# A change to a kernel

A Trainium2 kernel in raw Bass. Each change is traced through the code before it is run; then its result is given, and at the end why.

## The inputs

From the reference program:

~~~python
D_MODEL = 1024
BATCH = 1
SEQ = 512
DEPTH = 2
GRID_W = 64
CTX_LEN = 256
HEAD_DIM = 64
ROPE_BASE = 10000.0
EPS = 1e-6
NEG_INF = -1e30
ATTN_SCALE = HEAD_DIM ** -0.5
Q_BLOCK = 128
CHUNK = 128
A_GROUPS = 4
A_GROUP_DIM = 128
A_WIDTH = A_GROUPS * A_GROUP_DIM
B_HEADS = 4
B_QK_WIDTH = 2 * B_HEADS * HEAD_DIM
B_V_DIM = 2 * HEAD_DIM
B_V_WIDTH = B_HEADS * B_V_DIM
KV_START = 2 * A_WIDTH + B_QK_WIDTH
EVEN_IN = 2 * A_WIDTH + 2 * B_QK_WIDTH + B_V_WIDTH
EVEN_OUT = A_WIDTH + B_V_WIDTH
C_HEADS = 16
C_KV_HEADS = 4
C_GROUP = C_HEADS // C_KV_HEADS
WINDOW = 128
C_Q_WIDTH = C_HEADS * HEAD_DIM
C_KV_WIDTH = C_KV_HEADS * HEAD_DIM
C_IN = C_Q_WIDTH + 2 * C_KV_WIDTH
FFN_HIDDEN = ((8 * D_MODEL + 3 * 256 - 1) // (3 * 256)) * 256
N_EVEN = (DEPTH + 1) // 2
N_ODD = DEPTH // 2
ALPHA = (2 * DEPTH) ** 0.25
BETA = (8 * DEPTH) ** -0.25
LN_EPS = 1e-6
D_FF = ((math.ceil(8 * D_MODEL / 3) + 255) // 256) * 256
RWKV_HEAD = 64
D_A = 3 * D_MODEL // 4
H_A = D_A // RWKV_HEAD
def setup_inputs(seed=0):
    out = dict(first_inputs(seed))
    for name, value in second_inputs(seed + 1).items():
        if name != "x":
            out[name + "_2"] = value
    return out
def setup_inputs(seed=0):
    import zlib
    import numpy as np
    out = dict(_drawn_inputs(seed))
    spreads = {}
    factors = {'norm1_g': 8.0,
     'norm2_g': 6.718,
     'sgu_b': 3.604,
     'diff_lq1': 200.0,
     'diff_lk1': 4.423,
     'diff_lq2': 4.447,
     'diff_subln_g': 8.0,
     'odd_sink': 8.0,
     'final_g': 2.812,
     'ctx_2': 14.806,
     'ada_b_2': 5.44,
     'ev_w2_2': 8.0,
     'ev_a0_2': 8.0,
     'ev_a2_2': 6.339,
     'ev_k_k_2': 170.932,
     'ev_k_a_2': 6.936,
     'ev_r_k_2': 3.054,
     'ev_lnx_g_2': 200.0,
     'ev_lnx_b_2': 200.0,
     'ev_pool_scale_2': 37.187,
     'od_rpb_2': 64.0}
    for name, (base, spread) in spreads.items():
        noise = np.random.default_rng([zlib.crc32(name.encode()), seed]).standard_normal(out[name].shape)
        drawn = base * np.exp(spread * noise) if base else spread * noise
        out[name] = __import__('jax').numpy.asarray(drawn.astype(out[name].dtype))
    for name, factor in factors.items():
        out[name] = (out[name] * factor).astype(out[name].dtype)
    return out
~~~

## The kernel

This version passes the check below. Parts that the changes do not touch are left out, as marked.

~~~python
import math
from contextlib import ExitStack
import concourse.bass as bass
from concourse import mybir
F32 = mybir.dt.float32
F32R = mybir.dt.float32r
ALU = mybir.AluOpType
ACT = mybir.ActivationFunctionType
AX = mybir.AxisListType
P = 128
D = 1024
KC = D // P
# ... lines 13 to 18 left out
HALF = FC // 2
# ... lines 20 to 25 left out
ALPHA = 4 ** 0.25
# ... lines 27 to 62 left out
    def sem(self, name):
        s = self.k.nc.alloc_semaphore(f"{self.name}_{self.k.stage_no}_{name}", num=self.ids.pop(0))
        self.mine.append(s)
        return s
# ... lines 67 to 91 left out
        before = self.base[stage][slot] + sum(1 for e in pattern[:j] if e[0] == slot)
        return slot, before, sum(1 for e in pattern if e[0] == slot)
# ... lines 94 to 124 left out
        slot, before, per = self.count(self.at, j)
# ... lines 126 to 130 left out
        slot, before, per = self.count(self.at, j)
        eng.wait_ge(self.used[slot], per * i + before + 1)
class Split:
    def __init__(self, k, st, slots, width=KC * P):
        self.k, self.slots = k, slots
        self.high = st.sb("high", [P, slots, width], F32R)
        self.low = st.sb("low", [P, slots, width], F32R)
# ... lines 138 to 142 left out
    def write_high(self, act, i, j, base=0):
        feed = self.k.feed
        slot, before, per = feed.count(feed.at, j)
# ... lines 146 to 148 left out
        act.activation(self.high[:, j % self.slots, 0:w], feed.ring[:, slot, 0:w], ACT.Copy).then_inc(self.high_ready, 1)
    def write_low(self, pool, i, j, base=0):
        feed = self.k.feed
        slot, before, per = feed.count(feed.at, j)
        w = feed.plan[feed.at][2][j][1].shape[2]
        pool.wait_ge(self.high_ready, self.entry(i, j, base) + 1)
        pool.tensor_tensor(self.low[:, j % self.slots, 0:w], feed.ring[:, slot, 0:w],
                           self.high[:, j % self.slots, 0:w].bitcast(F32), ALU.subtract).then_inc(feed.used[slot], 1)
    def wait(self, pe, i, j):
        feed = self.k.feed
        slot, before, per = feed.count(feed.at, j)
# ... lines 160 to 168 left out
class VectorProducts:
# ... lines 170 to 173 left out
    def scalar(self, act):
        act.wait_ge(self.zeroed, 1)
        for s, name in enumerate(self.names):
            ins = act.activation(self.vec[:, :, s], col(self.k, name, 0, KC), ACT.Silu)
        ins.then_inc(self.vec_ready, 1)
# ... lines 179 to 202 left out
class SideModulation:
    def __init__(self, k, st, names, groups=6 * D // 512, bank=6, at=0):
# ... lines 205 to 220 left out
    def copy_by_scalar(self, act, group):
# ... lines 222 to 224 left out
        act.activation(self.rows[:, :], self.acc, ACT.Copy).then_inc(self.rows_copied, 1)
# ... lines 226 to 241 left out
def program(nc, io, out):
# ... lines 243 to 246 left out
    with ExitStack() as ctx:
# ... lines 248 to 256 left out
        k.ps = ctx.enter_context(nc.psum_tensor("ps", [P, 8, 512], F32))
# ... lines 258 to 336 left out
class channel_mixer(mixer):
    def __init__(self, k, tokens):
        self.k, self.tokens = k, tokens
    def __enter__(self):
        k = self.k
        self.stack = ExitStack()
        whole, crossed = [P, KC, self.tokens], [P, 3, 4, self.tokens // 2]
# ... lines 344 to 348 left out
        k.hn, k.cross = (highs[0], lows[0]), (highs[1], lows[1])
# ... lines 350 to 363 left out
def weight_plan(io):
# ... lines 365 to 368 left out
    def ffn(g, u, d):
        pairs = d[:, :, 0:(HALF - 1) * P].rearrange("(h q n) p (c w) -> h c q p n w", h=2, q=2, w=2 * P)
        singles = d.rearrange("(h n) p (c w) -> h c p n w", h=2, w=P)
        def down(m):
            if m >= 2 * (PHASES - 1):
                return singles[m - 2 * (PHASES - 1), HALF - 1]
            half, chunks = divmod(m // 2, HALF // 2)
# ... lines 376 to 428 left out
        norm = rms_stream(k, st, TOK, "mixer", 0, bank=5, r=3)
# ... lines 430 to 494 left out
def place_bias(k, sp, c):
    left = GRID_W - 16
    padded = k.padded.rearrange("(h r) c -> h r c", h=16)
    for half in range(2):
        for r in range(8):
            dst = k.bias_table[:, half, r, c, :, :]
            sp.dma_start(dst, padded[:, 7 - r:15 - r, left + 7 - 8 * half - c:left + 39 - 8 * half - c]).then_inc(k.bias_sem, 16)
# ... lines 502 to 505 left out
class StreamSums:
    def __init__(self, k, st, tokens, bank, updated, base, squares=None, per=1):
        self.per = per
        self.k, self.tokens, self.bank, self.updated, self.base, self.sq = k, tokens, bank, updated, base, squares
        self.squared, self.summed = st.sem("stream_squared"), st.sem("stream_summed")
    def scalar(self, act, c):
        act.wait_ge(self.updated, self.base + self.per * (c + 1))
        if c >= len(self.sq):
            act.wait_ge(self.summed, c - len(self.sq) + 1)
        act.activation(self.sq[c % len(self.sq)], self.k.h[:, c, 0:self.tokens], ACT.Square).then_inc(self.squared, 1)
# ... lines 516 to 523 left out
class TokenSums:
# ... lines 525 to 528 left out
        self.high, self.low = st.sb("factor_high", [P, self.q], F32R), st.sb("factor_low", [P, self.q], F32R)
    def build(self, act):
        act.activation(self.pick[:, :, :], self.k.ones[:, :].unsqueeze(1).to_broadcast([P, 4, P]), ACT.Copy, scale=0.0)
        act.drain()
        for i in range(4):
            rows = slice(32 * i, 32 * i + 32)
            ins = act.activation(self.pick[rows, i, :], self.k.ones[rows, :], ACT.Copy, scale=1.0 / 32)
        ins.then_inc(self.picks_ready, 1)
# ... lines 537 to 556 left out
class NormedStream:
    crosses = False
    def __init__(self, k, st, tokens, scale_at, shift_at, gain, offset=None, kept=False, context=False, by_columns=False,
                 squares=None, root_stays=False, rooted=False, bank=6, r=2, vectors=None):
        self.rooted = rooted
        self.k, self.tokens, self.normed = k, tokens, LAT if context else tokens
# ... lines 563 to 567 left out
        self.sq = st.sb("norm_sq", [P, 4, tokens if self.crosses else TOK]) if squares is None else squares
# ... lines 569 to 576 left out
        self.high_ready, self.low_ready, self.low_pool = st.sem("norm_stream_high"), st.sem("norm_stream_low"), st.sem("norm_low_pool")
        self.by_pool = () if by_columns else (2, 4, 6)
# ... lines 579 to 590 left out
    def wait(self, pe, c):
        if c in self.by_pool:
            pe.wait_ge(self.low_pool, self.by_pool.index(c) + 1)
        else:
            pe.wait_ge(self.low_ready, c + 1 - sum(1 for e in self.by_pool if e < c))
    def after_split(self, pool):
        pool.wait_ge(self.split_ready, 1)
    def gpsimd(self, pool, only=None):
        k, n = self.k, self.tokens
        for c in self.by_pool if only is None else (only,):
            pool.wait_ge(self.high_ready, c + 1)
            pool.tensor_tensor(k.hn[1][:, c, 0:n], self.sq[:, c % 4, 0:n], k.hn[0][:, c, 0:n].bitcast(F32),
                               ALU.subtract).then_inc(self.low_pool, 1)
    def tensor(self, pe):
        n = self.normed
        if self.offset is not None:
            pe.wait_ge(self.mean_split, 1)
            self.sums.spread(pe, self.root).then_inc(self.mean_spread, 1)
            for c in range(KC):
                pe.wait_ge(self.squared, c + 1)
                self.sums.add(pe, self.bank, self.sq[:, c % 4, 0:n], c == 0, c == KC - 1).then_inc(self.summed, 1)
        pe.wait_ge(self.split_ready, 1)
        self.sums.spread(pe, self.root).then_inc(self.spread, 1)
    def squares(self, act):
        n = self.normed
        for c in range(KC):
# ... lines 617 to 619 left out
            act.activation(self.sq[:, c % 4, 0:n], self.k.h[:, c, 0:n], ACT.Square).then_inc(self.squared, 1)
# ... lines 621 to 630 left out
    def high(self, act, chunks=range(KC)):
        k = self.k
        for c in chunks:
# ... lines 634 to 636 left out
            for a, b, s in spans(self.tokens):
# ... lines 638 to 643 left out
                for to, part in pieces:
                    ins = act.activation(to, part, ACT.Identity, bias=self.shifts[:, c, s:s + 1])
            if self.by_columns or c in self.by_pool:
                act.drain()
                slot = 2 + c % 2 if self.by_columns else c % 4
                ins = act.activation(k.hn[0][:, c, 0:self.tokens], self.sq[:, slot, 0:self.tokens], ACT.Copy)
            ins.then_inc(self.high_ready, 1)
    def slot(self, c):
        return c % 2 if self.by_columns else c % 4
    def low(self, dve, c):
        k = self.k
        dve.wait_ge(self.high_ready, c + 1)
        if self.by_columns:
            n = self.tokens
            dve.tensor_tensor(k.hn[1][:, c, 0:n], self.sq[:, 2 + c % 2, 0:n], k.hn[0][:, c, 0:n].bitcast(F32),
                              ALU.subtract).then_inc(self.low_ready, 1)
            return
        for a, b, s in spans(self.tokens):
            ins = dve.scalar_tensor_tensor(out=k.hn[1][:, c, a:b], in0=self.sq[:, c % 4, a:b], scalar=self.shifts[:, c, s:s + 1],
                                           in1=k.hn[0][:, c, a:b].bitcast(F32), op0=ALU.add, op1=ALU.subtract)
        ins.then_inc(self.low_ready, 1)
    def scale(self, dve, c):
        if c - 4 in self.by_pool:
            dve.wait_ge(self.low_pool, self.by_pool.index(c - 4) + 1)
        elif c >= 4 and self.by_pool:
            dve.drain()
        for a, b, s in spans(self.tokens):
            dst, src, gain = self.sq[:, self.slot(c), a:b], self.k.h[:, c, a:b], self.gains[:, c, s:s + 1]
            if b > self.normed:
                ins = dve.tensor_scalar(dst, src, gain, None, ALU.mult)
            else:
                ins = dve.scalar_tensor_tensor(out=dst, in0=src, scalar=gain, in1=self.root[:, a:b], op0=ALU.mult, op1=ALU.mult)
        ins.then_inc(self.scaled, 1)
# ... lines 677 to 737 left out
    def keep(self, dve):
# ... lines 739 to 743 left out
        if self.context:
            ins = dve.tensor_scalar(k.h[:, :, n:TOK], k.h[:, :, n:TOK], ALPHA, None, ALU.mult)
        for c in range(KC if self.offset is not None else 0):
            ins = dve.tensor_scalar(k.h[:, c, 0:n], k.h[:, c, 0:n], self.keeps[:, 1, c:c + 1], None, ALU.add)
        ins.then_inc(self.keep_done, 1)
        dve.drain()
def rms_stream(k, st, tokens, which, layer, kind=NormedStream, **more):
    scale_at, shift_at, gain = (1, 0, "norm1") if which == "mixer" else (4, 3, "norm2")
    return kind(k, st, tokens, scale_at, shift_at, col(k, gain, layer * KC, KC), **more)
def layer_stream(k, st, tokens, which, n, kind=NormedStream, **more):
# ... lines 754 to 758 left out
        for low in range(2):
# ... lines 760 to 781 left out
def layer_norm(k, tokens, which, bank):
    with ExitStack() as k.tmp, Stage(k, "layernorm") as st:
        sums = TokenSums(k, st, tokens)
        sq = st.sb("sq", [P, 4, TOK])
# ... lines 786 to 794 left out
        def _(pe):
            pe.wait_ge(mean_split, 1)
            sums.spread(pe, mean).then_inc(mean_spread, 1)
            for c in range(KC):
                pe.wait_ge(squared, c + 1)
                sums.add(pe, 1, sq[:, c % 4, 0:tokens], c == 0, c == KC - 1).then_inc(summed, 1)
# ... lines 801 to 803 left out
        def _(act):
            sums.build(act)
            for c in range(KC):
# ... lines 807 to 809 left out
                act.activation(sq[:, c % 4, 0:tokens], k.h[:, c, 0:tokens], ACT.Square).then_inc(squared, 1)
# ... lines 811 to 830 left out
def tile_products(k, pe, i, j, dst, src, tokens, split=None, chunks=range(KC), first=True, last=True, between=None):
# ... lines 832 to 874 left out
def project_out(k, tokens, gate_at, squares, restore=False):
    with ExitStack() as k.tmp, Stage(k, "project") as st:
# ... lines 877 to 880 left out
        sq = st.sb("sq", [P, 2, tokens]) if squares else None
# ... lines 882 to 894 left out
        def _(act):
            split.write_high(act, 0, 0)
            for c in range(KC):
                act.activation(mixed[0][:, c, :], k.mo[:, c, 0:tokens], ACT.Copy).then_inc(high_ready, 1)
# ... lines 899 to 907 left out
        def _(pe):
# ... lines 909 to 916 left out
            for c in range(KC):
# ... lines 918 to 921 left out
                if c:
                    first_tile(c - 1, split.low, mixed[0])
            first_tile(KC - 1, split.low, mixed[0])
# ... lines 925 to 936 left out
        def _(dve):
            split.write_low(dve, 0, 0)
            for c in range(KC):
                dve.wait_ge(high_ready, c + 1)
                dve.tensor_tensor(mixed[1][:, c, :], k.mo[:, c, 0:tokens], mixed[0][:, c, :].bitcast(F32),
                                  ALU.subtract).then_inc(low_ready, 1)
# ... lines 943 to 949 left out
def residual(k, dve, tokens, gate_at, n, r):
    for a, b, s in spans(tokens):
        hs = k.h[:, bass.ds(n, 1), a:b].rearrange("p a t -> p (a t)")
        ins = dve.scalar_tensor_tensor(out=hs, in0=region(k, r)[:, a:b], scalar=k.mod[:, bass.ds(n + gate_at * KC, 1), s],
                                       in1=hs, op0=ALU.mult, op1=ALU.add)
    return ins
# ... lines 956 to 990 left out
PLAIN = 2
PHASES = FC // 2
def pair_chunk(n):
    paired = HALF - 1
    half, chunk = divmod(n, paired) if n < 2 * paired else (n - 2 * paired, paired)
    return HALF * half + chunk
def operand_order():
    order = [(name, n) for n in range(PLAIN) for name in ("a11", "a12", "a21", "a22")]
    order += [("a11", PLAIN), ("a12", PLAIN)]
    for n in range(PLAIN, FC):
# ... lines 1001 to 1003 left out
        order += [("a22", n), ("s4", n)]
        order += [("down", 2 * (n - PLAIN)), ("down", 2 * (n - PLAIN) + 1)]
# ... lines 1006 to 1012 left out
OPERAND_AT = {name: e for e, name in enumerate(OPERANDS)}
PRODUCTS = [(name, n) for name, n in OPERANDS if name != "down" and n >= PLAIN]
PRODUCT_AT = {name: p for p, name in enumerate(PRODUCTS)}
TAKEN_AT = {name: e for e, name in enumerate(name for name in PRODUCTS if name[0] != "a11")}
FEED_TILES = list(dict.fromkeys(operand_tile(name, n) for name, n in OPERANDS))
FEED_AT = {tile: j for j, tile in enumerate(FEED_TILES)}
class CrossedStream(NormedStream):
    crosses = True
    def __init__(self, k, st, tokens, *more, fourth=None, scratch=None, **named):
# ... lines 1022 to 1027 stand in the diff
    def second_half(self):
        return [(max(a, self.half), b, s) for a, b, s in spans(self.tokens)]
    def values(self, name, c):
        h, n = self.half, self.tokens
        if name in ("t1", "t2", "t3"):
            j = int(name[1]) - 1
            return tuple(x[:, j, c, :] for x in self.k.cross)
        row, cols = {"b11": (c, slice(0, h)), "t4": (c, slice(h, n)), "b21": (c + 4, slice(0, h)), "b22": (c + 4, slice(h, n))}[name]
        return tuple(x[:, row, cols] for x in self.k.hn)
    def prepare(self, dve):
        super().prepare(dve)
        dve.drain()
        dve.tensor_tensor(self.step_shifts[:, :, :], self.shifts[:, 4:8, :], self.shifts[:, 0:4, :], ALU.subtract)
        dve.tensor_tensor(self.context_shifts[:, :], self.shifts[:, 0:4, 1], self.shifts[:, 0:4, 0], ALU.subtract)
# ... lines 1042 to 1048 stand in the diff
        dve.drain()
        for a, b, s in self.second_half():
            if s:
                dve.scalar_tensor_tensor(out=t1[:, a - h:b - h], in0=upper[:, a:b], scalar=self.context_shifts[:, c:c + 1],
                                         in1=upper[:, a - h:b - h], op0=ALU.add, op1=ALU.subtract)
            else:
                dve.tensor_tensor(t1[:, a - h:b - h], upper[:, a:b], upper[:, a - h:b - h], ALU.subtract)
        for a, b, s in self.second_half():
            step, op = (self.shifts[:, c, s:s + 1], ALU.subtract) if shifted else (self.step_shifts[:, c, s:s + 1], ALU.add)
# ... lines 1058 to 1082 stand in the diff
        high, low = (x[:, 0:4, self.half:self.tokens] for x in self.k.hn)
        pool.tensor_tensor(low, self.fourth[:, :, :], high.bitcast(F32), ALU.subtract).then_inc(self.fourth_low, 1)
    def keep_scale(self, dve, c):
        k, n = self.k, self.normed
        dve.scalar_tensor_tensor(out=k.h[:, c, 0:n], in0=k.h[:, c, 0:n], scalar=self.keeps[:, 0, c:c + 1],
                                 in1=self.root, op0=ALU.mult, op1=ALU.mult).then_inc(self.keep_scaled, 1)
    def keep_shift(self, act, c):
        k, n = self.k, self.normed
        act.wait_ge(self.keep_scaled, c + 1)
        act.activation(k.h[:, c, 0:n], k.h[:, c, 0:n], ACT.Identity, bias=self.keeps[:, 1, c:c + 1]).then_inc(self.keep_shifted, 1)
class Operands:
    SLOTS = 6
    def __init__(self, k, st):
        self.k = k
        self.high, self.low = (st.sb(name, [P, self.SLOTS, 512], F32R) for name in ("high", "low"))
# ... lines 1098 to 1100 left out
    def raw(self, name, n):
# ... lines 1102 to 1105 left out
        else:
            second = name in ("a12", "a22")
        return self.k.ring[:, slot, 512 * second:512 * second + 512]
    def source(self, name, n):
        return self.sums[:, int(name[1]) - 1, :] if name[0] == "s" else self.raw(name, n)
    def wait_raw(self, eng, name, n):
        slot, before, _ = self.k.feed.count(self.k.feed.at, FEED_AT[operand_tile(name, n)])
        eng.wait_ge(self.k.feed.landed[slot], 16 * (before + 1))
    def write_high(self, act, e):
# ... lines 1115 to 1119 left out
        if name[0] == "s":
            act.wait_ge(self.sums_ready, 4 * (n - PLAIN) + int(name[1]))
        else:
            self.wait_raw(act, name, n)
        act.activation(self.high[:, e % self.SLOTS, :], self.source(name, n), ACT.Copy).then_inc(self.high_ready, 1)
    def write_low(self, pool, e):
# ... lines 1126 to 1128 left out
        pool.tensor_tensor(self.low[:, slot, :], self.source(name, n), self.high[:, slot, :].bitcast(F32), ALU.subtract).then_inc(self.low_ready, 1)
# ... lines 1130 to 1132 left out
        else:
            last = name == "a22" or name == "a12" and n < PLAIN or name == "s4" and n == PLAIN
# ... lines 1135 to 1138 left out
    def add_first_two(self, dve, n):
        self.wait_raw(dve, "a11", n)
        self.wait_raw(dve, "a22", n)
        if n > PLAIN:
            dve.wait_ge(self.low_ready, OPERAND_AT["s3", n - 1] + 1)
        dve.tensor_tensor(self.sums[:, 0, :], self.raw("a21", n), self.raw("a22", n), ALU.add).then_inc(self.sums_ready, 1)
        dve.drain()
        dve.tensor_tensor(self.sums[:, 1, :], self.sums[:, 0, :], self.raw("a11", n), ALU.subtract).then_inc(self.sums_ready, 1)
    def add_last_two(self, dve, n):
        dve.tensor_tensor(self.sums[:, 2, :], self.raw("a11", n), self.raw("a21", n), ALU.subtract).then_inc(self.sums_ready, 1)
        if n > PLAIN:
            dve.wait_ge(self.low_ready, OPERAND_AT["s4", n - 1] + 1)
        dve.drain()
        dve.tensor_tensor(self.sums[:, 3, :], self.raw("a12", n), self.sums[:, 1, :], ALU.subtract).then_inc(self.sums_ready, 1)
# ... lines 1153 to 1159 left out
    def wait_product(self, eng, name, n):
        eng.wait_ge(self.products, OPERAND_AT[name, n] + 1)
def feed_forward(k, tokens, gate_at, squares, stream, next_c=None, next_bias=None):
    feed, side = k.feed, k.side
    H = tokens // 2
    UNITS = 2 if tokens == TOK else 1
    PER = KC * UNITS
    with ExitStack() as k.tmp, Stage(k, "feed") as st:
        operands, table = Operands(k, st), st.sb("table", [P, 1])
# ... lines 1169 to 1172 left out
        with ExitStack() as front:
            rest = k.tmp
            with ExitStack() as k.tmp:
                fourth = st.sb("norm_fourth", [P, 4, H])
            k.tmp = front
            norm = stream(st, vectors=vectors, fourth=fourth, scratch=upper[:, :])
# ... lines 1179 to 1192 left out
        def hidden(n, low):
            return hid[:, (n + 1) % 3, low, :]
# ... lines 1195 to 1200 left out
        def later_banks(n):
            return (6,) if norm.kept and n == PLAIN else (4, 5, 6)
# ... lines 1203 to 1254 left out
        def _(pe):
# ... lines 1256 to 1259 left out
            def opening():
# ... lines 1261 to 1269 left out
                for b, names in ((0, ("a11", "a12")), (2, ("a21", "a22"))):
                    for part, name in enumerate(names):
                        slot = OPERAND_AT[name, 0] % operands.SLOTS
                        for j in range(4):
                            c = 4 * part + j
                            norm.wait(pe, c)
                            for half in range(2):
                                mm = pe.matmul(k.ps[:, b + half, 0:H], operands.high[:, slot, P * j:P * j + P],
                                               k.hn[1][:, c, H * half:H * half + H], start=False, stop=c == KC - 1)
                        mm.then_inc(operands.products, 1)
                side_pair(1)
            def plain(n):
                for b, names in ((0, ("a11", "a12")), (2, ("a21", "a22"))):
                    pe.wait_ge(multiplied if b else gated, n)
                    for part, name in enumerate(names):
                        slot = operands.wait(pe, OPERAND_AT[name, n])
                        for j in range(4):
                            c, cols = 4 * part + j, slice(P * j, P * j + P)
                            high, low = operands.high[:, slot, cols], operands.low[:, slot, cols]
                            for half in range(2):
                                dst, at = k.ps[:, b + half, 0:H], slice(H * half, H * half + H)
                                pe.matmul(dst, high, k.hn[0][:, c, at], start=c == 0, stop=False)
                                pe.matmul(dst, high, k.hn[1][:, c, at], start=False, stop=False)
                                mm = pe.matmul(dst, low, k.hn[0][:, c, at], start=False, stop=c == KC - 1)
                        mm.then_inc(operands.products, 1)
                    side_pair(2 * n + b // 2)
            def product(name, n, values):
                p = PRODUCT_AT[name, n]
                if p < 4:
                    pe.wait_ge(gated if p < 2 else multiplied, PLAIN)
                else:
                    before, m = PRODUCTS[p - 4]
                    if name in ("s2", "s1") and n > PLAIN:
                        pe.wait_ge(y_free, PER // 2 * (n - 1 - PLAIN) + last_unit(n - 1, 0 if name == "s2" else 1) + 1)
                    elif before == "a11":
                        pe.wait_ge(s1_ready, m - PLAIN + 1)
# ... lines 1306 to 1309 left out
                for c in range(4):
                    cols = slice(c * P, (c + 1) * P)
                    high, low = operands.high[:, slot, cols], operands.low[:, slot, cols]
# ... lines 1313 to 1315 left out
                    mm = pe.matmul(dst, low, vh, start=False, stop=c == 3)
                mm.then_inc(operands.products, 1)
            def unit_products(phase, u, chunks):
                t, a, b = unit_columns(u)
                dst = unit_bank(phase, u, b - a)
                for i in chunks:
                    entry, at = down_operand(phase, t, i)
                    slot = operands.wait(pe, OPERAND_AT["down", entry])
                    high, low = operands.high[:, slot, at:at + P], operands.low[:, slot, at:at + P]
# ... lines 1325 to 1327 left out
                    mm = pe.matmul(dst, low, values[0], start=False, stop=i == 1)
# ... lines 1329 to 1332 left out
            def down(phase, units):
# ... lines 1334 to 1337 left out
                else:
                    n = PLAIN + 2 * phase + (1 if units[0] else 0)
                    if n < FC - 1:
                        pe.wait_ge(s1_ready, n - PLAIN + 2)
                    wait_taken(pe, *(("a12", n + 1) if n < FC - 1 else ("s3", n)))
                    if n > PLAIN:
                        pe.wait_ge(y_free, PER // 2 * (n - PLAIN))
# ... lines 1345 to 1365 left out
            for n in range(1, PLAIN):
                plain(n)
            product("a11", PLAIN, "b11")
            product("a12", PLAIN, "b21")
            pe.wait_ge(norm.cross_low, 4)
            for n in range(PLAIN, FC):
                product("s2", n, "t2")
                product("s1", n, "t1")
                product("s3", n, "t3")
# ... lines 1375 to 1378 left out
                if n == PLAIN:
                    pe.wait_ge(norm.fourth_low, 1)
                product("a22", n, "t4")
                product("s4", n, "b22")
                if n == (PLAIN + 1 if norm.kept else PLAIN):
# ... lines 1384 to 1389 left out
        def _(act):
            def following(name, n):
                operands.write_high(act, OPERAND_AT[name, n] + operands.SLOTS)
            def plain_gate(n):
                operands.wait_product(act, "a12", n)
                act.activation(halves(gate(n)), k.ps[:, 0:2, 0:H], ACT.Silu).then_inc(gated, 1)
            def first_copy(n):
                operands.wait_product(act, "a11", n)
                if n > PLAIN:
                    wait_taken(act, "s2", n - 1)
                act.activation(s1[:, :], bank("a11", n), ACT.Copy).then_inc(s1_ready, 1)
                following("a11", n)
                following("a12", n)
# ... lines 1403 to 1409 stand in the diff
                    operands.wait_product(act, "down", 4 * ((n - 3) // 2) + 3)
                act.activation(hidden(n, 0), gate(n), ACT.Copy).then_inc(hid_high_ready, 1)
            def keep_some(n, part):
                if norm.kept and n < PLAIN + 2:
                    norm.keep_shift(act, 4 * (n - PLAIN) + part)
            def side_tiles(m):
                for tile in range(2 * m, 2 * m + 2) if next_c else ():
                    side.issue(act, side.at, 0, only=tile)
            operands.write_high(act, 0)
            operands.write_high(act, 1)
# ... lines 1420 to 1425 left out
            side_tiles(1)
            following("a11", 0)
            plain_gate(0)
            following("a12", 0)
            following("a21", 0)
            norm.high_cross(act, 0)
            following("a22", 0)
            side_tiles(2)
            norm.high_cross(act, 1)
            following("a11", 1)
            following("a12", 1)
            side_tiles(3)
# ... lines 1438 to 1450 stand in the diff
                following("s1", n)
                keep_some(n, 0)
                following("s3", n)
                keep_some(n, 1)
                if n < FC - 1:
                    first_copy(n + 1)
                    side_tiles(3 + n)
                keep_some(n, 2)
                following("a22", n)
                following("s4", n)
# ... lines 1461 to 1463 left out
                for j in range(2):
                    following("down", 2 * (n - PLAIN) + j)
            put_hidden(FC - 1)
# ... lines 1467 to 1471 left out
        def _(dve):
            def lower_left(n):
                operands.wait_product(dve, "a12", n)
                dve.wait_ge(s1_ready, n - PLAIN + 1)
                dve.tensor_tensor(gate(n)[:, 0:H], s1[:, :], bank("a12", n), ALU.add).then_inc(taken, 1)
            def plain_multiply(n):
                operands.wait_product(dve, "a22", n)
                dve.wait_ge(gated, n + 1)
                g = halves(gate(n))
                dve.tensor_tensor(g, g, k.ps[:, 2:4, 0:H], ALU.mult).then_inc(multiplied, 1)
            def residual_unit(phase, u):
# ... lines 1483 to 1487 left out
                for lo, hi, s in spans(tokens):
                    lo, hi = max(a, lo), min(b, hi)
                    if lo < hi:
                        hs = k.h[:, t, lo:hi]
                        ins = dve.scalar_tensor_tensor(out=hs, in0=src[:, lo - a:hi - a], scalar=k.mod[:, t + gate_at * KC, s:s + 1],
                                                       in1=hs, op0=ALU.mult, op1=ALU.add)
                ins.then_inc(y_free, 1)
# ... lines 1495 to 1497 left out
            def put_low(n):
                dve.wait_ge(hid_high_ready, n + 1)
                dve.tensor_tensor(hidden(n, 1), gate(n), hidden(n, 0).bitcast(F32), ALU.subtract).then_inc(hid_low_ready, 1)
            def keep_some(n, part):
                if norm.kept and n < PLAIN + 2:
                    norm.keep_scale(dve, 4 * (n - PLAIN) + part)
                    if n == PLAIN + 1 and part == 3:
                        dve.drain()
                        dve.sem_inc(norm.root_free, 1)
            if next_c:
                sm.products.clear(dve)
            norm.vector(dve)
            norm.cross(dve, 0)
            plain_multiply(0)
            norm.cross(dve, 1)
            if next_c:
                sm.take(dve, 0)
            norm.cross(dve, 2)
# ... lines 1516 to 1523 stand in the diff
                sm.take(dve, 1)
            first, second = slice(0, H), slice(H, tokens)
            for n in range(PLAIN, FC):
                put_low(n - 1)
                operands.wait_product(dve, "s2", n)
                dve.tensor_tensor(u2[:, :], s1[:, :], bank("s2", n), ALU.add).then_inc(taken, 1)
                dve.drain()
                keep_some(n, 0)
                operands.wait_product(dve, "s1", n)
                dve.tensor_tensor(gate(n)[:, second], u2[:, :], bank("s1", n), ALU.add).then_inc(taken, 1)
                dve.drain()
                keep_some(n, 1)
                operands.wait_product(dve, "s3", n)
# ... lines 1537 to 1542 left out
                operands.wait_product(dve, "a22", n)
                dve.tensor_tensor(upper[:, first], upper[:, first], bank("a22", n), ALU.add).then_inc(taken, 1)
# ... lines 1545 to 1561 left out
            put_low(FC - 1)
# ... lines 1563 to 1573 left out
def project_in(k, name, work, slots, q_tokens, rope=False, more=None, stream=None):
# ... lines 1575 to 1582 left out
    with ExitStack() as k.tmp, Stage(k, name) as st:
        split = Split(k, st, slots)
        norm = stream(st) if stream else None
# ... lines 1586 to 1658 left out
        def _(act):
# ... lines 1660 to 1670 left out
            for n, (kind, tiles, first) in enumerate(work):
                last = entries[n] + len(tiles) - 1
                if kind == "v":
                    if norm and norm.kept and not groups:
                        act.wait_ge(norm.keep_done, 1)
                    for t in range(T):
# ... lines 1677 to 1681 left out
                        act.activation(k.v[:, t, P * first:P * (first + len(tiles))], k.ps[:, bank, 0:P * len(tiles)],
                                       ACT.Copy).then_inc(values_copied, 1)
                    groups += 1
                    refill(n)
                else:
# ... lines 1687 to 1692 left out
                    act.activation(dst[:, 0:tokens], src, ACT.Copy, scale=scale).then_inc(feature_copied, 1)
# ... lines 1694 to 1713 left out
class PairAttention:
# ... lines 1715 to 1741 left out
        before = 2 if self.narrow else 1
# ... lines 1743 to 1785 left out
    def prepare(self, dve, n, s, parts, bound=HUGE):
# ... lines 1787 to 1789 left out
        for m, (a, b, added) in enumerate(parts):
            last = m == len(parts) - 1
            least = self.negmax[:, n % 2, s:s + 1] if last else self.least[:, n % 2, s:s + 1]
            ins = dve.tensor_tensor_reduce(self.scores[:, s, self.lead + a:self.lead + b], self.score_area(n, s)[:, a:b], added,
                                           -1.0, bound, ALU.add, ALU.min, least)
            if last:
                ins.then_inc(self.max_ready, 1)
# ... lines 1797 to 1810 left out
    def scalar(self, act):
# ... lines 1812 to 1819 left out
        def copy(n, s):
# ... lines 1821 to 1824 left out
            act.activation(self.turned[:, n % 2, s, 0:P * len(steps[n]["blocks"])], area, ACT.Copy).then_inc(self.turned_ready, 1)
# ... lines 1826 to 1840 left out
def gating_mlp(k):
    nc, feed = k.nc, k.feed
    T, G = TOK // P, 4
    with Stage(k, "gating") as st:
        split = Split(k, st, 5)
        norm = rms_stream(k, st, TOK, "mixer", 0, rooted=True, r=3, squares=k.mo[:, 0:4, :])
# ... lines 1847 to 1929 left out
        def _(dve):
            norm.vector(dve)
            for t in range(T):
# ... lines 1933 to 1936 left out
                for g in range(G):
                    ins = dve.bn_aggr(mv[:, t, g, :], stats[:, t, g, :])
            ins.then_inc(var_ready, 1)
# ... lines 1940 to 1942 left out
            for g in range(G):
                for t in range(T):
                    part = v[:, t, g * P:(g + 1) * P]
                    ins = dve.tensor_scalar(part, part, mv[:, t, g, 0:1], rstd[:, t, g:g + 1], ALU.subtract, ALU.mult)
                ins.then_inc(normed, 1)
# ... lines 1948 to 1958 left out
def diff_attention(k):
    H, T = 4, TOK // P
    N = H * T
    FIRST = 2 * KC
    with Stage(k, "diff") as st:
# ... lines 1964 to 2007 left out
        def _(pe):
            def scores(n):
# ... lines 2010 to 2014 left out
                for at, (a, b) in enumerate(u["keys"]):
                    for s in range(2):
                        half = slice(64 * s, 64 * s + 64)
# ... lines 2018 to 2061 left out
        def _(act):
# ... lines 2063 to 2070 left out
            def copy(n):
# ... lines 2072 to 2074 left out
                act.activation(turned[:, n % 2, 0:units[n]["n"]], region(k, 2, units[n]["n"]), ACT.Copy).then_inc(turned_ready, 1)
# ... lines 2076 to 2088 left out
            for h in range(H):
                act.wait_ge(head_turned, h + 1)
                act.activation(k.mo[:, 4 + h, :], region(k, h % 2), ACT.Copy, scale=gain[:, :]).then_inc(head_read, 1)
# ... lines 2092 to 2234 left out
        for half in range(2):
# ... lines 2236 to 2239 left out
def neighbourhood_attention(k):
    LEFT = {0: [(128, 256), (64, 128)], 1: [(128, 384)], 2: [(256, 512)], 3: [(384, 512), (0, 64)]}
    AT, WIDTH = (256, 0, 0, 448), (192, 256, 256, 192)
    with Stage(k, "neighbour") as st:
# ... lines 2244 to 2274 left out
        def _(pool):
            def mask_bias(pair, s):
# ... lines 2277 to 2279 left out
                raw = raw_bias[:, s, :].rearrange("p (r j c) -> p j r c", r=8, j=4)
# ... lines 2281 to 2327 left out
def shift_mix(dve, dst, raw, own, before, after):
    for op in range(3):
        for a, n, off in ((0, LAT, 1), (LAT, CTX, LAT + 2)):
            d = dst[:, a:a + n]
            if op == 0:
                ins = dve.tensor_scalar(d, raw[:, off:off + n], own, None, ALU.mult)
            else:
                o = off - 1 if op == 1 else off + 1
                ins = dve.scalar_tensor_tensor(out=d, in0=raw[:, o:o + n], scalar=before if op == 1 else after, in1=d,
# ... lines 2337 to 2340 left out
RAWW = TOK + 3
# ... lines 2342 to 2344 left out
def lora_and_pooling(k):
    feed = k.feed
    wide_high, wide_low, _ = k.lora
    with Stage(k, "lora") as st:
# ... lines 2349 to 2357 left out
        raw = lora_raw(k)
# ... lines 2359 to 2376 left out
        def _(pool):
# ... lines 2378 to 2382 left out
            pool.memset(raw[:, :, :], 0.0).then_inc(zeroed, 1)
# ... lines 2384 to 2404 left out
        def _(act):
# ... lines 2406 to 2410 left out
            for at, j in enumerate(LORA_ORDER):
                if at == 4:
                    act.wait_ge(mixed, 2)
                    act.activation(wd, wd, ACT.Tanh)
                    act.activation(wide_high[:, 1, :], ad, ACT.Copy).then_inc(high_ready, 1)
                    act.drain()
                    act.activation(wide_high[:, 0, :], wd, ACT.Copy).then_inc(high_ready, 1)
# ... lines 2418 to 2423 left out
                for a, n, off in (((0, LAT, 1), (LAT, CTX, LAT + 2)) if j < 3 else seqs):
                    dst = raw[:, j, off:off + n] if j < 3 else pads[0][:, j - 3, off:off + n]
                    ins = act.activation(dst, region(k, at % 4)[:, a:a + n], ACT.Copy)
                ins.then_inc(copied, 1)
        @st.block.vector
        def _(dve):
# ... lines 2430 to 2453 left out
            for a, n, off in seqs:
                ins = dve.tensor_tensor(pooled[:, :, a:a + n], pooled[:, :, a:a + n], pads[0][:, :, off:off + n], ALU.subtract)
            ins.then_inc(pooled_ready, 1)
            for j, dst in enumerate((wd, ad)):
                dve.wait_ge(copied, j + 3)
                shift_mix(dve, dst, raw[:, j, :], own[:, j:j + 1], mu(0, j), mu(1, j)).then_inc(mixed, 1)
# ... lines 2460 to 2463 left out
QT = TOK // 4
# ... lines 2465 to 2494 left out
def rwkv_in(k):
# ... lines 2496 to 2498 left out
    with Stage(k, "rwkv_in") as st:
        split = Split(k, st, 4)
        sums = HeadSums(k, st)
        raw = st.sb("raw", [P, 3, RAWW])
        mix, unit = st.sb("mix", [P, 2, 3, TOK]), st.sb("unit", [P, 2, TOK])
        sq, root = st.sb("sq", [P, TOK]), st.sb("root", [P, QT])
# ... lines 2505 to 2530 left out
        def _(pool):
            st.clear_last(pool)
            sums.clear(pool)
            for e in range(1, 3 * PAIRS):
                split.write_low(pool, 0, e)
                if e == 1:
                    for at in (0, LAT + 1, TOK + 2):
                        ins = pool.memset(raw[:, :, at:at + 1], 0.0)
                    ins.then_inc(padded, 1)
        @st.block.tensor
        def _(pe):
# ... lines 2542 to 2544 left out
            def add_squares(i):
# ... lines 2546 to 2550 left out
                sums.quarters(pe, 6, sq).then_inc(summed, 1)
# ... lines 2552 to 2569 left out
        def _(act):
# ... lines 2571 to 2579 left out
            for i in range(PAIRS):
                for m in range(3):
# ... lines 2582 to 2590 left out
                    act.activation(raw[:, m, LAT + 2:TOK + 2], region(k, t % 3)[:, LAT:TOK], ACT.Copy).then_inc(copied, 1)
# ... lines 2592 to 2642 left out
def rwkv_pairs(k):
# ... lines 2644 to 2646 left out
    GR = NCH // 2
# ... lines 2648 to 2652 left out
    with Stage(k, "rwkv") as st:
# ... lines 2654 to 2680 left out
        t1, root = st.sb("t1", [P, TOK]), st.sb("root", [P, QT])
        S = {n: st.sem(n) for n in (
            "constants", "par_landed", "own_ready", "wa_landed", "landed", "val_even", "val_odd", "prep_done",
            "decay_done", "decay_ready", "decay_free", "a_done", "a_ready", "lin_ready", "cum_ready", "exp_ready", "op_done",
            "v_turned", "v_copied", "l_done", "lt_ready", "turn_done", "turn_copied",
            "ct_ready", "xd_first", "g_done", "g_copied", "u_done", "x_ready", "join_even", "join_odd",
            "state_ready", "z_done", "z_copied", "sa_done", "sa_copied", "ds_done", "y_done",
# ... lines 2688 to 2734 left out
        def _(pool):
            st.clear_last(pool)
            sums.clear(pool)
            def low_weights(j):
                pool.wait_ge(S["wa_high_ready"], j + 1)
                pool.tensor_tensor(wa_low[:, j % 2, :], wa[:, :], wa_high[:, j % 2, :].bitcast(F32), ALU.subtract).then_inc(S["wa_split"], 1)
# ... lines 2741 to 2756 left out
            def add_bonus(e):
                pool.wait_ge(S["affine_done"], e + 1)
                pool.wait_ge(S["bonus_ready"], e + 1)
                pool.tensor_tensor(k.mo[:, e, :], k.mo[:, e, :], t1[:, :], ALU.add).then_inc(S["added"], 1)
# ... lines 2761 to 2780 left out
            def recur(i):
                j = i + 1
                if j < PAIRS:
                    for c in range(2):
# ... lines 2785 to 2790 left out
                        pool.tensor_tensor(xd[:, d, gs, :], ident2[:, :].unsqueeze(1).to_broadcast([P, GR, RC]), ct[:, d, gs, :],
                                           ALU.subtract).then_inc(S["xd_first"], 1)
# ... lines 2793 to 2805 left out
        def _(pe):
# ... lines 2807 to 2862 left out
            def variance(e):
                pe.wait_ge(S["y_copied"], e + 1)
                sums.quarters(pe, 4, t1).then_inc(S["var_done"], 1)
# ... lines 2866 to 3032 left out
        def _(act):
            def split_weights(j):
# ... lines 3035 to 3037 left out
                act.activation(wa_high[:, j % 2, :], wa[:, :], ACT.Copy).then_inc(S["wa_high_ready"], 1)
            def half_bias(j, n):
                return halves_of[:, j, n:n + 1]
            def tanh_decay(j, d):
# ... lines 3042 to 3047 left out
                act.activation(decay, decay, ACT.Copy, scale=0.5, bias=0.5).then_inc(S["decay_ready"], 1)
# ... lines 3049 to 3064 left out
            def copy_g(i, l, c):
# ... lines 3066 to 3069 left out
                act.activation(flat(g[:, d, gs, :]), k.ps[:, c, 0:GR * 32], ACT.Copy).then_inc(S["g_copied"], 1)
            def copy_join(i, c):
# ... lines 3072 to 3074 left out
                act.activation(flat(g[:, d, gs, :]), k.ps[:, c, 0:GR * 32], ACT.Copy).then_inc(S["g_copied"], 1)
            def join(i, c):
                d, gs = COMBOS[c]
                act.wait_ge(S["u_done"], 20 * i + 16 + c + 1)
                for h in range(2):
                    qs = QUADS[2 * h + d]
                    ins = act.activation(xd[qs, d, gs, 32 - 32 * d:64 - 32 * d], k.ps[qs, c, GR * 32:GR * 64].rearrange("p (n c) -> p n c", c=32),
                                         ACT.Copy, scale=-1.0)
                ins.then_inc(S["join_odd"], 1)
            def square_y(e):
                act.wait_ge(S["y_done"], e + 1)
                act.activation(t1[:, :], R2, ACT.Square)
                act.activation(k.mo[:, e, :], R2, ACT.Copy).then_inc(S["y_copied"], 1)
# ... lines 3088 to 3140 left out
            def copy_values(j, part):
                act.wait_ge(S["v_turned"], 2 * j + part + 1)
                lo, hi = ((0, 8), (8, 12))[part]
                act.activation(flat(vt[:, j % 2, lo:hi, :]), k.ps[:, 7, 0:(hi - lo) * RC], ACT.Copy).then_inc(S["v_copied"], 1)
            def copy_turned(j, w):
                u, d = divmod(w, 2)
                act.wait_ge(S["turn_done"], 12 * j + w + 1)
                act.activation(turned[:, d, 2 * u:2 * u + 2, :, :].rearrange("p n b c -> p (n b c)"), k.ps[:, 7, 0:4 * RC],
                               ACT.Copy).then_inc(S["turn_copied"], 1)
            def recur(i):
                j = i + 1
                for s in range(NCH):
                    if i >= 0:
                        for d in range(2):
                            act.wait_ge(S["z_done"], 24 * i + (2 * s + d + 1))
                            act.activation(zs[:, d, :], k.ps[:, d, 0:64], ACT.Copy).then_inc(S["z_copied"], 1)
# ... lines 3157 to 3176 left out
        def _(dve):
# ... lines 3178 to 3231 left out
            def join(i, c):
                d, gs = COMBOS[c]
                dve.wait_ge(S["u_done"], 20 * i + 16 + c + 1)
                for h in range(2):
                    qs = QUADS[2 * h + d]
                    ins = dve.tensor_scalar(xd[qs, d, gs, 32 - 32 * d:64 - 32 * d], k.ps[qs, c, GR * 32:GR * 64].rearrange("p (n c) -> p n c", c=32),
# ... lines 3238 to 3451 left out
~~~

## The check

Each version is built for the chip and then run in the instruction-level simulator with its race detector on. The run must end, and the outputs must be finite and agree with the reference within bounds. A version can fail by a data race, a semaphore race, a deadlock, NaN or inf, wrong values, a read of memory that it has not written, or a refusal by the build. The simulator fills memory that was never written with NaN and refuses most reads of bytes that still belong to an earlier tile.

## Change 1, to the kernel above

~~~diff
--- before.py
+++ after.py
@@ -1022,6 +1022,7 @@
         super().__init__(k, st, tokens, *more, **named)
         self.half, self.fourth, self.scratch = tokens // 2, fourth, scratch
         self.crossed, self.cross_high, self.cross_low = st.sem("norm_crossed"), st.sem("norm_cross_high"), st.sem("norm_cross_low")
+        self.fourth_raw = st.sem("norm_fourth_raw")
         self.fourth_high, self.fourth_low = st.sem("norm_fourth_high"), st.sem("norm_fourth_low")
         self.root_free = st.sem("norm_root_free")
         self.keep_scaled, self.keep_shifted = st.sem("norm_keep_scaled"), st.sem("norm_keep_shifted")
@@ -1042,7 +1043,7 @@
     def cross(self, dve, c):
         h, upper, lower = self.half, self.scratch, self.sq[:, c, :]
         shifted = c + 4 in self.by_pool
-        t1, t2, t3 = (self.k.cross_raw[:, j, c, :] for j in range(3))
+        t1, t2, t3 = self.k.cross_raw[:, 0, c, :], lower[:, h:self.tokens], self.k.cross_raw[:, 2, c, :]
         for a, b, s in spans(self.tokens):
             dve.scalar_tensor_tensor(out=upper[:, a:b], in0=self.k.h[:, c, a:b], scalar=self.gains[:, c, s:s + 1],
                                      in1=self.root[:, a:b], op0=ALU.mult, op1=ALU.mult)
@@ -1058,25 +1059,33 @@
             dve.scalar_tensor_tensor(out=t3[:, a - h:b - h], in0=lower[:, a:b], scalar=step, in1=upper[:, a:b], op0=op, op1=ALU.subtract)
         dve.drain()
         if shifted:
-            dve.tensor_tensor(t2, lower[:, h:self.tokens], t1, ALU.subtract)
-            dve.drain()
-            dve.tensor_tensor(self.fourth[:, c, :], lower[:, 0:h], t2, ALU.subtract).then_inc(self.crossed, 1)
+            dve.wait_ge(self.low_pool, self.by_pool.index(c + 4) + 1)
+            dve.tensor_tensor(t2, t2, t1, ALU.subtract).then_inc(self.crossed, 1)
         else:
             for a, b, s in self.second_half():
-                dve.scalar_tensor_tensor(out=t2[:, a - h:b - h], in0=lower[:, a:b], scalar=self.shifts[:, c + 4, s:s + 1],
-                                         in1=t1[:, a - h:b - h], op0=ALU.add, op1=ALU.subtract)
-            dve.drain()
-            dve.scalar_tensor_tensor(out=self.fourth[:, c, :], in0=lower[:, 0:h], scalar=self.shifts[:, c + 4, 0:1],
-                                     in1=t2, op0=ALU.add, op1=ALU.subtract).then_inc(self.crossed, 1)
-        dve.drain()
+                ins = dve.scalar_tensor_tensor(out=t2[:, a - h:b - h], in0=t2[:, a - h:b - h], scalar=self.shifts[:, c + 4, s:s + 1],
+                                               in1=t1[:, a - h:b - h], op0=ALU.add, op1=ALU.subtract)
+            ins.then_inc(self.crossed, 1)
+    def add_fourth(self, dve, c):
+        h, lower, t2 = self.half, self.sq[:, c, :], self.sq[:, c, self.half:self.tokens]
+        if c + 4 in self.by_pool:
+            ins = dve.tensor_tensor(self.fourth[:, c, :], lower[:, 0:h], t2, ALU.subtract)
+        else:
+            ins = dve.scalar_tensor_tensor(out=self.fourth[:, c, :], in0=lower[:, 0:h], scalar=self.shifts[:, c + 4, 0:1],
+                                           in1=t2, op0=ALU.add, op1=ALU.subtract)
+        ins.then_inc(self.fourth_raw, 1)
     def high_cross(self, act, c):
         act.wait_ge(self.crossed, c + 1)
-        act.activation(self.k.cross[0][:, :, c, :], self.k.cross_raw[:, :, c, :], ACT.Copy).then_inc(self.cross_high, 1)
+        high, raw = self.k.cross[0], self.k.cross_raw
+        act.activation(high[:, 0:3:2, c, :], raw[:, 0:3:2, c, :], ACT.Copy)
+        act.activation(high[:, 1, c, :], self.sq[:, c, self.half:self.tokens], ACT.Copy).then_inc(self.cross_high, 1)
     def low_cross(self, pool, c):
         pool.wait_ge(self.cross_high, c + 1)
         high, low = (x[:, :, c, :] for x in self.k.cross)
-        pool.tensor_tensor(low, self.k.cross_raw[:, :, c, :], high.bitcast(F32), ALU.subtract).then_inc(self.cross_low, 1)
+        pool.tensor_tensor(low[:, 0:3:2, :], self.k.cross_raw[:, 0:3:2, c, :], high[:, 0:3:2, :].bitcast(F32), ALU.subtract)
+        pool.tensor_tensor(low[:, 1, :], self.sq[:, c, self.half:self.tokens], high[:, 1, :].bitcast(F32), ALU.subtract).then_inc(self.cross_low, 1)
     def high_fourth(self, act):
+        act.wait_ge(self.fourth_raw, 4)
         act.activation(self.k.hn[0][:, 0:4, self.half:self.tokens], self.fourth[:, :, :], ACT.Copy).then_inc(self.fourth_high, 1)
     def low_fourth(self, pool):
         pool.wait_ge(self.fourth_high, 1)
@@ -1403,7 +1412,8 @@
             def put_hidden(n):
                 act.wait_ge(multiplied, n + 1)
                 if n == 0:
-                    act.wait_ge(norm.crossed, 4)
+                    act.wait_ge(norm.fourth_raw, 4)
+                    act.wait_ge(norm.cross_low, 4)
                 if n == 2:
                     act.wait_ge(norm.fourth_low, 1)
                 if n >= 3:
@@ -1438,13 +1448,12 @@
             plain_gate(1)
             norm.high_cross(act, 2)
             norm.high_cross(act, 3)
-            put_hidden(0)
             following("a21", 1)
             following("a22", 1)
-            operands.wait_product(act, "a22", 1)
+            first_copy(PLAIN)
+            side_tiles(4)
             norm.high_fourth(act)
-            side_tiles(4)
-            first_copy(PLAIN)
+            put_hidden(0)
             for n in range(PLAIN, FC):
                 following("s2", n)
                 put_hidden(n - 1)
@@ -1516,8 +1525,11 @@
             norm.cross(dve, 3)
             if not norm.kept:
                 dve.sem_inc(norm.root_free, 1)
+            plain_multiply(1)
+            dve.drain()
+            for c in range(4):
+                norm.add_fourth(dve, c)
             put_low(0)
-            plain_multiply(1)
             dve.drain()
             lower_left(PLAIN)
             if next_c:
~~~

### Trace

1. The diff, in order.
- New semaphore `fourth_raw`.
- `cross`: `t2` moves from `cross_raw[:, 1, c]` to `sq[:, c, h:tokens]`. A `low_pool` wait is added, the `fourth` write and the last drain go, and `crossed` now follows `t2`.
- New `add_fourth`: reads both halves of `sq[:, c]`, writes `fourth[:, c]`, increments `fourth_raw`.
- `high_cross` and `low_cross` are each split in two, rows 0 and 2 from `cross_raw`, row 1 from `sq`.
- `high_fourth` waits for `fourth_raw` 4.
- `put_hidden(0)` waits for `fourth_raw` 4 and `cross_low` 4 in place of `crossed` 4.
- ScalarE: `first_copy(PLAIN)` and `side_tiles(4)` move before `high_fourth`, `put_hidden(0)` moves last, and the direct wait on product a22,1 goes.
- VectorE: `plain_multiply(1)`, a drain and four `add_fourth` calls come before `put_low(0)`.

2. Does `t2` overwrite a chunk that is still needed? Slot c holds chunk c+4. `t3` reads `lower[:, a:b]` in the second half, then `dve.drain()`, then `t2` is written in place. `t1` was computed from `upper` before an earlier drain. With tokens 768, h is 384: columns 384 to 767 are replaced, and columns 0 to 383 stay for `add_fourth`. The values are right.

3. Other readers of those columns. For c=0 the chunk is 4, in `by_pool` at index 1, so the wait is `low_pool` 2. For c=2 it is chunk 6, index 2, wait 3. GpSimd increments in the order 2, 4, 6, so these are exact and cover `pool.tensor_tensor(... self.sq[:, c % 4 ...])`. For c=1 and 3 (chunks 5 and 7), the low part is made by `low` on VectorE after `high_ready` 6 and 8, so ScalarE has finished its read, and the drains in `cross` put VectorE's own read ahead of the write. Closed.

4. Does the added `low_pool` wait block? GpSimd's low of chunks 4 and 6 waits for `high_ready` 5 and 7, which ScalarE gives during the norm, and `low(dve, 7)` has already needed 8. The calls on GpSimd's queue are left out; PE needs `low_pool` 3 for product a22,0. No printed line makes them wait for `crossed`.

5. The removed trailing drain. After `t2` of c, the next `cross` writes `upper`, which `t2` does not read, and different columns of `cross_raw`. `plain_multiply(0)` touches the gate and PSUM. After `cross(3)`, `sem_inc(root_free)` may fire while `t2` runs, but `root` was read before two drains. Before `add_fourth` reads `t2` there is a new `dve.drain()`. Closed.

6. Splitting. `high[:, 0:3:2, c, :]` selects rows 0 and 2, row 1 comes from `sq`. Shapes are [128,2,384] and [128,384], fp32 in and F32R out as before. The increment sits on the second instruction of a FIFO engine. On GpSimd the two instructions are independent and share no bytes, so the core skew that the Trainium skill describes under "GPSIMD Engine Reference" has no read-after-write to harm. All operands are SBUF.

7. `high_fourth` writes `hn[0][:, 0:4, 384:768]`, which PE reads through `plain(1)`. The direct wait on a22,1 is gone. `fourth_raw` 4 comes from VectorE after `plain_multiply(1)`, whose first line is `wait_product(dve, "a22", n)`. The order is carried transitively. Product a11,2 uses b11, columns 0 to 383, and a12,2 uses rows 4 to 7. Neither meets the write.

8. Deadlock? ScalarE's `first_copy(2)` waits for product a11,2, index p=0, which waits for `gated` 2, given by `plain_gate(1)`. Its operand, entry 8, was written by `following("a21", 0)`. The `following` calls inside write entries 14 and 15, freed by products 8 and 9. PE reaches 9 before `pe.wait_ge(norm.cross_low, 4)`. Then `high_fourth` needs VectorE: `plain_multiply(1)` needs entries up to 7 and `gated` 2. Then `put_hidden(0)` needs `cross_low` 4, which needs `cross_high` 4, already issued. GpSimd's place for `low_fourth` is left out; it would block only if put before the low part of entry 8 or 9, and no printed line puts it there. `put_low(0)` then waits for `hid_high_ready` 1. No printed cycle.

9. `gate` reuse: `lower_left(2)` writes `gate(2)` after `put_low(0)` and a drain; `put_low(0)` waits for ScalarE's read in `put_hidden(0)`. `plain_multiply(1)` uses another gate that `plain_gate(1)` filled already. Closed.

10. Memory shared with `hid`. The old wait in `put_hidden(0)` suggests that `hid` reuses the norm's buffers. Readers of `sq` are now VectorE's `add_fourth`, ScalarE's `high_cross` and GpSimd's `low_cross`. The waits `fourth_raw` 4 and `cross_low` 4 cover the other two engines, and `cross_low` 4 also covers ScalarE's own reads, since `low_cross` waits for `cross_high`. `hidden(2)` keeps its `fourth_low` wait.

11. Does `fourth` share bytes with `sq`? `fourth` is allocated in an `ExitStack` that closes before the norm is built, so its 4·384·4 = 6144 bytes may lie under the norm's first buffers. If part of it covers a `t2` half of `sq`, an `add_fourth` write could meet GpSimd's `low_cross(0)`. In the passing code `cross(0)` wrote `fourth[:, 0]` with no printed wait for GpSimd's read of `sq[:, 0]`, so the start of `fourth` does not seem to be in `sq`; for rows 1 to 3 `plain_multiply(0)` supplied the order. In the new code ScalarE's reads in `high_cross(0)` and `(1)` precede `plain_gate(1)`, hence `gated` 2. For GpSimd, `following("a11", 1)` probably fills an s operand and waits for `sums_ready`. The VectorE body prints no call to the adds before its loop, so GpSimd may make them, perhaps after `low_cross(0)`. The allocation lines and GpSimd's order are left out, so this remains possible, not shown.

12. The semaphore pool gains one id, and its list is not shown.

13. The forecast is a pass. The riskiest new access is `t2` in `sq`, closed against chunk lows by `low_pool` 2 and 3 and against `hid` by `cross_low` 4. The leading alternative is a race through the layout of `fourth`.

Verdict before the run: it passes the check (chance of passing: 64 in 100).

### Result

The version passed the check. It also gave the right result on a Trainium2 chip.

## Why change 1 passed

A near version failed with a data race:

~~~text
RaceCondition: Single-core race (core 0)
WRITE(feed_7_hid) without proper synchronization with prior op READ(feed_7_norm_sq) which is Pool instruction #59, but this WRITE is only synchronized with Pool instructions through #57.
Prior Instruction I-4233 :  PL TensorTensor out=[dt.float32r@cross_low6_set+1920:[[4608, 128], [1, 384]]] in=[dt.float32@feed_7_norm_sq_set+1152:[[3072, 128], [1, 384]], dt.float32@cross_high6_set+1920:[[4608, 128], [1, 384]]] op=AluOpType.subtract  update:S[feed_7_norm_cross_low]++1
[cut]
~~~

From that version to this one:

~~~diff
--- before.py
+++ after.py
@@ -1414,4 +1414,5 @@
                 if n == 0:
                     act.wait_ge(norm.fourth_raw, 4)
+                    act.wait_ge(norm.cross_low, 4)
                 if n == 2:
                     act.wait_ge(norm.fourth_low, 1)
@@ -1527,10 +1528,11 @@
             plain_multiply(1)
             dve.drain()
-            lower_left(PLAIN)
             for c in range(4):
                 norm.add_fourth(dve, c)
+            put_low(0)
+            dve.drain()
+            lower_left(PLAIN)
             if next_c:
                 sm.take(dve, 1)
-            put_low(0)
             first, second = slice(0, H), slice(H, tokens)
             for n in range(PLAIN, FC):
~~~

The message shows that `hid` overlaps `norm_sq`. The easiest break is therefore an early write to `hid`, in `put_hidden(0)` or `put_low(0)`. Change 1 puts `t2` in `sq[:, c, h:tokens]`, so GpSimd's `low_cross` now reads `sq` late. The old wait, `norm.crossed` 4, does not order GpSimd's `low_cross`. `norm.fourth_raw` 4 covers `add_fourth`, and `cross_low` 4 covers ScalarE's own reads, since `low_cross` waits for `cross_high`. GpSimd is covered by `act.wait_ge(norm.cross_low, 4)`, whose increment sits on the second `low_cross` instruction, the one that reads `sq`.

The near version lacks that wait. Its message names the read at `norm_sq_set+1152`, which is 1·768 + 384: the `t2` half of slot 1. The output `cross_low6_set+1920` is row 1, chunk 1, so this is the second instruction of `low_cross(1)`. The `hid` write is ordered only through Pool #57, while that read is #59. The message is cut before the writer; likely it is `put_low(0)`. `put_low(0)` follows `put_hidden(0)` through `hid_high_ready`.

The rule comes from the message and the code: a write over reused bytes must be ordered after the last read of every engine that still reads them. The other differing hunk puts `lower_left(PLAIN)` after `put_low(0)`. The message does not concern it.

The trace in hindsight. The forecast was right. Step 10 decided it: it inferred the reuse from the old wait and closed GpSimd's reads with `cross_low` 4. The near message confirms that `hid` overlaps `norm_sq`.

Step 2 is false in one detail: "`t1` was computed from `upper` before an earlier drain". Both `t1` and `t3` stand between the two printed drains, so the single drain after `t3` is the one that separates `t1` from `t2`. The finding stands.

Steps 4, 8, 9, 11 and 12 rested on left-out lines. The pass settles that this version has no reported deadlock, no race through `fourth` in the simulator, and enough semaphore ids. The named second doubt, `fourth` over `sq`, did not appear; its layout stays unprinted.

To carry over. When a change moves an intermediate into a buffer whose bytes a later tile reuses, list every engine that now reads it, and check that the reusing write waits for each engine's last read, not only for the producer's increment.
